# A change to a kernel

A Trainium2 kernel in Tile. Each change is traced through the code before it is run; then its result is given, and at the end why.

## The inputs

From the reference program:

~~~python
D_MODEL = 1024
BATCH = 1
SEQ = 2048
DEPTH = 1
CONV_WIDTH = 256
CONV_GROUPS = 4
DW_CONV_LEN = 31
GDN_HEADS = 4
GDN_HEAD_DIM = 64
GDN_WIDTH = GDN_HEADS * GDN_HEAD_DIM
GDN_SHORT_CONV = 4
GDN_CHUNK = 64
DIFF_HEADS = 4
DIFF_QK_DIM = 64
DIFF_V_DIM = 2 * DIFF_QK_DIM
DIFF_WIDTH = DIFF_HEADS * DIFF_V_DIM
MIX_WIDTH = CONV_WIDTH + GDN_WIDTH + DIFF_WIDTH
ATTN_BLOCK = 128
D_FF = -(-(8 * D_MODEL) // (3 * 256)) * 256
RMS_EPS = 1e-6
LN_EPS = 1e-5
IN_CONV = 2 * CONV_WIDTH
IN_GDN_QKV = 3 * GDN_WIDTH
IN_GDN_Z = GDN_WIDTH
IN_GDN_AB = 2 * GDN_HEADS
IN_DIFF_QK = DIFF_HEADS * 2 * DIFF_QK_DIM
IN_DIFF_V = DIFF_WIDTH
SPLIT_1 = IN_CONV
SPLIT_2 = SPLIT_1 + IN_GDN_QKV
SPLIT_3 = SPLIT_2 + IN_GDN_Z
SPLIT_4 = SPLIT_3 + IN_GDN_AB
SPLIT_5 = SPLIT_4 + IN_DIFF_QK
SPLIT_6 = SPLIT_5 + IN_DIFF_QK
IN_WIDTH = SPLIT_6 + IN_DIFF_V
kernel_name = 'hymba_style_conv_gdn_diffattn_block'
_first_inputs = setup_inputs
_narrow_inputs = setup_inputs
~~~

The reference program's inputs, by name, type and shape:

~~~text
x: float32 [1, 2048, 1024]
norm1_g: float32 [1, 1024]
w_in: float32 [1, 1024, 3080]
conv_dw_w: float32 [1, 31, 256]
conv_dw_b: float32 [1, 256]
conv_ln_g: float32 [1, 256]
conv_ln_b: float32 [1, 256]
gdn_conv_w: float32 [1, 4, 768]
gdn_a_log: float32 [1, 4]
gdn_dt_bias: float32 [1, 4]
gdn_norm_w: float32 [1, 64]
diff_lambda: float32 [1, 4, 64]
diff_subln_w: float32 [1, 128]
w_out: float32 [1, 1024, 1024]
norm2_g: float32 [1, 1024]
w_ffn_in: float32 [1, 1024, 5632]
w_ffn_out: float32 [1, 2816, 1024]
final_norm_g: float32 [1024]
~~~

## The kernel

This version passes the check below. Parts that the changes do not touch are left out, as marked.

~~~python
from contextlib import ExitStack
import numpy as np
import concourse.bass as bass
import concourse.tile as tile
from concourse import mybir
from concourse.masks import make_identity
from concourse._compat import with_exitstack
F32 = mybir.dt.float32
F32R = mybir.dt.float32r
AF = mybir.ActivationFunctionType
ALU = mybir.AluOpType
AX = mybir.AxisListType
PSUM = bass.MemoryType.PSUM
DRAM = bass.MemoryType.DRAM
P = 128
S = 2048
D = 1024
KD = D // P
U = 512
NU = S // U
TU = U // P
IN_W = 3080
H = 4
C = 64
DFF = 2816
NF = DFF // P
WS = 1024
SLOPES = [2.0 ** (-2 * (i + 1)) for i in range(H)]
NEG = -1e30
COL_CONV = 0
COL_QKV = 512
COL_Z = 1280
COL_DQ = 1544
COL_DK = 2056
COL_DV = 2568
def bcast(ap, n):
    return ap.unsqueeze(len(ap.shape)).to_broadcast(list(ap.shape) + [n])
@with_exitstack
def body(ctx: ExitStack, tc: tile.TileContext, x, norm1_g, w_in, conv_dw_w, conv_dw_b,
         conv_ln_g, conv_ln_b, gdn_conv_w, gdn_a_log, gdn_dt_bias, gdn_norm_w, diff_lambda,
         diff_subln_w, w_out, norm2_g, w_ffn_in, w_ffn_out, final_norm_g, out, dbg=None):
    nc = tc.nc
    V, G, A, T = nc.vector, nc.gpsimd, nc.scalar, nc.tensor
    dbg = dbg or {}
    xf = x.rearrange("b s d -> (b s) d")
    of = out.rearrange("b s d -> (b s) d")
    dram = ctx.enter_context(tc.tile_pool(name="dram", bufs=1, space=DRAM))
    yT = dram.tile([D, S], F32, name="yT", tag="yT")
    qs = dram.tile([2, H, P, S], F32, name="qs", tag="qs")
    ks = dram.tile([2, H, P, S], F32, name="ks", tag="ks")
    vs = dram.tile([2, S, 512], F32, name="vs", tag="vs")
    xp = dram.tile([U, D], F32, name="xp", tag="xp")
    zd = dram.tile([S, 256], F32, name="zd", tag="zd")
    gL = [dram.tile([H, U, C], F32, name=f"gL{u}", tag=f"gL{u}") for u in range(NU)]
    gT = [dram.tile([2, 2, H, 8, 32, 32], F32, name=f"gT{u}", tag=f"gT{u}") for u in range(NU)]
    const = ctx.enter_context(tc.tile_pool(name="const", bufs=1))
    ident = const.tile([P, P], F32, name="ident", tag="ident")
    make_identity(nc, ident)
    def cst(shape, name):
        return const.tile(shape, F32, name=name, tag=name)
    nhalf = cst([P, 32], "nhalf")
    V.memset(nhalf, -0.5)
    magic = float(0x5F3759DF)
    def rsqrt_v(pool, name, x, n):
        y = pool.tile([P, n], F32, name=f"{name}y", tag=f"rsy{n}", bufs=1)
        t = pool.tile([P, n], F32, name=f"{name}t", tag=f"rst{n}", bufs=1)
        yi, ti = y.bitcast(mybir.dt.int32), t.bitcast(mybir.dt.int32)
        V.tensor_scalar(ti, x.bitcast(mybir.dt.int32), 1, None, op0=ALU.logical_shift_right)
        V.tensor_scalar(yi, ti, -1.0, magic, op0=ALU.mult, op1=ALU.add)
        for _ in range(3):
            V.scalar_tensor_tensor(t, y, -0.5, y, op0=ALU.mult, op1=ALU.mult)
            V.tensor_tensor(t, t, x, op=ALU.mult)
            V.scalar_tensor_tensor(y, t, 1.5, y, op0=ALU.add, op1=ALU.mult)
        return y
    def rsqrt(out_, in_, n):
        G.tensor_tensor(out_, in_, nhalf[:, :n], op=ALU.pow)
    wpool = ctx.enter_context(tc.tile_pool(name="wpool", bufs=1))
    wcount = [0]
    def hp(n=4000):
        return tc.high_priority(offset=n)
    split = {}
    def load_w(src, a, b, key=None):
        i = wcount[0]
        wcount[0] += 1
        n = a * b
        w = wpool.tile([P, 2, WS], F32R, name=f"wp{i}", tag="wp", bufs=3)
        if key in split:
            with hp():
                nc.sync.dma_start(w[:, :, :n].bitcast(F32), split[key])
        else:
            raw = wpool.tile([P, WS], F32, name=f"wr{i}", tag="wraw", bufs=2)
            with hp():
                nc.sync.dma_start(raw[:, :n].rearrange("p (a b) -> p a b", a=a), src)
                for q in (slice(0, n // 2), slice(n // 2, n)):
                    A.copy(w[:, 0, q], raw[:, q])
                    G.tensor_tensor(w[:, 1, q], raw[:, q], w[:, 0, q].bitcast(F32), op=ALU.subtract)
            if key is not None:
                d = split[key] = dram.tile([P, 2, n], F32, name=f"ws{i}", tag=f"ws{i}")
                nc.sync.dma_start(d, w[:, :, :n].bitcast(F32))
        return tuple(w[:, l, :n].rearrange("p (a b) -> p a b", a=a) for l in range(2))
    def w_in_pieces(c0, n):
        v = w_in[0].rearrange("(k p) c -> p k c", p=P)
        ks_ = ((0, 4), (4, 8)) if n <= 256 else ((0, 3), (3, 6), (6, 8))
        return [(a, load_w(v[:, a:b, c0:c0 + n], b - a, n, ("i", c0, a))) for a, b in ks_]
    def w_col_piece(w, c0):
        key = ("i", c0) if w is w_in else None
        return load_w(w[0].rearrange("(k p) c -> p k c", p=P)[:, :, c0:c0 + P], KD, P, key)
    def mm3(ps, lh, ll, rh, rl, start, stop):
        T.matmul(ps, lhsT=lh, rhs=rh, start=start, stop=False)
        T.matmul(ps, lhsT=lh, rhs=rl, start=False, stop=False)
        T.matmul(ps, lhsT=ll, rhs=rh, start=False, stop=stop)
    class Rot:
        def __init__(self, shape, dt, *slots):
            self.shape, self.dt, self.slots, self.i = shape, dt, list(slots), 0
        def add(self, *slots):
            self.i = len(self.slots)
            self.slots += slots
        def __call__(self, name, shape=None):
            pool, tag = self.slots[self.i % len(self.slots)]
            self.i += 1
            return pool.tile(self.shape if shape is None else shape, self.dt if shape is None else F32, name=name,
                             tag=tag, bufs=1)
    def slots(pool, tag, n):
        return [(pool, f"{tag}{i}") for i in range(n)]
    def bank(*b):
        return Rot([P, 512], F32, *b)
    class Views:
        def __init__(self, dt, *parts):
            self.dt, self.parts, self.i = dt, parts, 0
        def __call__(self, name):
            v = self.parts[self.i % len(self.parts)]
            self.i += 1
            return v if self.dt is F32 else v.bitcast(self.dt)
    gctx = ctx.enter_context(ExitStack())
    gd = gctx.enter_context(tc.tile_pool(name="gd", bufs=1, side="right"))
    ps_sc = gctx.enter_context(tc.tile_pool(name="ps_sc", bufs=1, space=PSUM, side="right"))
    ps_mm = ctx.enter_context(tc.tile_pool(name="ps_mm", bufs=1, space=PSUM))
    mmt = bank(*slots(ps_mm, "mm", 2))
    p1b = ctx.enter_context(tc.tile_pool(name="p1b", bufs=1))
    p1ctx = ExitStack()
    p1 = p1ctx.enter_context(tc.tile_pool(name="p1", bufs=1))
    p1bctx = ExitStack()
    ps_tp = p1bctx.enter_context(tc.tile_pool(name="ps_tp", bufs=2, space=PSUM))
    ps_ga = p1bctx.enter_context(tc.tile_pool(name="ps_ga", bufs=1, space=PSUM))
    ps_ca = p1bctx.enter_context(tc.tile_pool(name="ps_ca", bufs=1, space=PSUM))
    x0 = [p1b.tile([P, D], F32, name=f"x1_0_{tt}", tag=f"x1{tt}") for tt in range(2)]
    xq = gd.tile([P, 3, D], F32, name="x1_0_2", tag="qtok", bufs=2)
    x0 += [xq[:, i] for i in range(2)]
    g1b = xq[:, 2]
    g1r = p1.tile([KD, P], F32, name="g1r", tag="cc")
    with hp(20000):
        nc.sync.dma_start(x0[0], xf[0:P, :])
        nc.sync.dma_start(g1b, norm1_g.to_broadcast([P, D]))
    for tt in range(1, TU):
        with hp(20000 if tt == 1 else 3000):
            nc.sync.dma_start(x0[tt], xf[tt * P:(tt + 1) * P, :])
    nc.sync.dma_start(g1r, norm1_g.rearrange("o (k p) -> (o k) p", p=P))
    g1T = cst([P, KD], "g1T")
    stg = p1.tile([40, 256], F32, name="stg", tag="pr")
    nc.sync.dma_start(stg[0:31, 0:256], conv_dw_w[0])
# ... lines 161 to 163 left out
    stq = gd.tile([4, 768], F32, name="stq", tag="L")
# ... lines 165 to 167 left out
    nw = cst([P, 1], "nw")
    nc.sync.dma_start(nw[0:64, :], gdn_norm_w.rearrange("o e -> e o"), allow_slow_non_contiguous=True)
    nc.sync.dma_start(nw[64:128, :], gdn_norm_w.rearrange("o e -> e o"), allow_slow_non_contiguous=True)
    alog = cst([P, H], "alog")
    nc.sync.dma_start(alog, gdn_a_log.to_broadcast([P, H]))
    dtb = cst([P, H], "dtb")
    nc.sync.dma_start(dtb, gdn_dt_bias.to_broadcast([P, H]))
    nea = cst([P, H], "nea")
    A.activation(nea, alog, AF.Exp)
# ... lines 177 to 183 left out
    G.affine_select(triu, bones, pattern=[[1, P]], compare_op=ALU.is_ge, fill=0.0, base=0,
                    channel_multiplier=-1)
# ... lines 186 to 196 left out
    V.memset(Sbd, 0.0)
    X64 = cst([P, H, TU, C], "X64")
    V.memset(X64, 0.0)
    hist4 = cst([P, 6, 3], "hist4")
    V.memset(hist4, 0.0)
    hist30 = cst([P, 2, 30], "hist30")
    V.memset(hist30, 0.0)
    def tpt(name):
        return ps_tp.tile([P, 512], F32, name=name, tag="tp")
    def sct_(name):
        return ps_sc.tile([P, 512], F32, name=name, tag="sc")
    def ln1(u):
        xts = list(x0) if u == 0 else []
        for tt in range(TU if u else 0):
            xt = p1b.tile([P, D], F32, name=f"x1_{u}_{tt}", tag=f"x1{tt % 2}")
            nc.scalar.dma_start(xt, xf[u * U + tt * P:u * U + (tt + 1) * P, :])
            xts.append(xt)
        hts = [(p1, p1b)[u % 2 == 0].tile([P, 2, 4, U], F32R, name=f"ht{u}_{g}", tag=f"ht{g}") for g in range(2)]
        for tt in range(TU):
            xt = xts[tt]
            ss = p1.tile([P, 1], F32, name=f"nss{u}_{tt}", tag="nss", bufs=2)
            s2 = p1.tile([P, 2], F32, name=f"ns2{u}_{tt}", tag="ns2", bufs=2)
            for g in range(2):
                xg, sq = xt[:, g * 512:(g + 1) * 512], hts[g][:, 0, :, tt * P:(tt + 1) * P]
                if u == 0 and g == 1:
                    V.tensor_tensor_reduce(out=sq, in0=xg.rearrange("p (k t) -> p k t", k=4),
# ... lines 223 to 250 left out
    def x_tile8(ps, hts, piece):
        wh, wl = piece
        for k in range(KD):
            g, kk = k // 4, k % 4
            mm3(ps, wh[:, k, :], wl[:, k, :], hts[g][:, 0, kk, :], hts[g][:, 1, kk, :], k == 0, k == KD - 1)
    def y_tile(ps, hts, pieces, tt):
        ts_ = slice(tt * P, (tt + 1) * P)
        for k0, (wh, wl) in pieces:
            for i in range(wh.shape[1]):
                k = k0 + i
                g, kk = k // 4, k % 4
                mm3(ps, hts[g][:, 0, kk, ts_], hts[g][:, 1, kk, ts_], wh[:, i, :], wl[:, i, :], k == 0, k == KD - 1)
    def gdn_conv(u, ps, ft, qtok):
        ut = p1.tile([P, 3 + U], F32, name=f"ut{u}_{ft}", tag="ut", bufs=2)
# ... lines 265 to 268 left out
        c = p1.tile([P, U], F32, name=f"cc{u}_{ft}", tag="cc")
# ... lines 270 to 272 left out
        tp = tpt(f"gtp{u}_{ft}")
        A.activation(tp, c, AF.Tanh, scale=0.5)
        V.scalar_tensor_tensor(ut[:, 0:U], tp, 1.0, c, op0=ALU.add, op1=ALU.mult)
        for tt in range(TU):
            T.transpose(tp[:, tt * P:(tt + 1) * P], ut[:, tt * P:(tt + 1) * P], ident)
        A.copy(qtok[:, :, ft * P:(ft + 1) * P], tp.rearrange("p (t c) -> p t c", t=TU))
    def sm(u, name, n=16, bufs=1):
        return gd.tile([P, n], F32, name=f"{name}{u}", tag=name, bufs=bufs)
    def v3(t):
        return t.rearrange("p (t h) -> p t h", h=H)
    def gdn_gates(u, abt):
        aa, e, s, y, g, be = (sm(u, n) for n in ("aa", "se", "ssx", "sy", "sg", "be"))
# ... lines 285 to 287 left out
        V.tensor_tensor(ab_, ab_, aa, op=ALU.min)
# ... lines 289 to 291 left out
        V.tensor_tensor(s, s, e, op=ALU.mult)
        V.tensor_tensor(y, s, s, op=ALU.mult)
# ... lines 294 to 296 left out
        V.scalar_tensor_tensor(p, p, 1.0, s, op0=ALU.add, op1=ALU.mult)
        V.tensor_scalar_max(aa, aa, 0.0)
        V.scalar_tensor_tensor(p, p, 2.0, aa, op0=ALU.mult, op1=ALU.add)
        V.tensor_tensor(v3(g), v3(p), nea.unsqueeze(1).to_broadcast([P, TU, H]), op=ALU.mult)
        A.activation(v3(be), abt[:, :, 4:8], AF.Tanh, scale=0.5)
        V.tensor_scalar(be, be, 0.5, 0.5, op0=ALU.mult, op1=ALU.add)
# ... lines 303 to 305 left out
        tp = tpt(f"gcs{u}")
# ... lines 307 to 315 left out
        return dict(g=v3(g), be=v3(be), G=v3(Gc), E1=v3(E1), Ek=v3(Ek),
                    EGL=EGL.rearrange("p (t h c) -> p t h c", h=H, c=2))
    def gdn_decays(u, sc):
        L = sc["L"] = gd.tile([P, H, TU, C], F32, name=f"L{u}", tag="L")
        QKT = sc["QKT"] = gd.tile([P, H, TU, C], F32, name=f"Q{u}", tag="QKT", bufs=2)
        def m4(m):
            return m.unsqueeze(1).unsqueeze(1).to_broadcast([P, 2, H, C])
        for t0 in range(0, TU, 2):
            t2 = slice(t0, t0 + 2)
            tg = gd.tile([P, 2, H, C], F32, name=f"tg{u}_{t0}", tag="dd")
            V.tensor_tensor(tg, m4(mT), bcast(sc["g"][:, t2, :], C), op=ALU.mult)
            gr = ps_ga.tile([P, 512], F32, name=f"gr{u}_{t0}", tag="ga")
            T.matmul(gr, lhsT=bones, rhs=tg.rearrange("p t h c -> p (t h c)"), start=True, stop=True)
            bm = gd.tile([P, 2, H, C], F32, name=f"bm{u}_{t0}", tag="tg")
            G.tensor_tensor(bm, m4(mN), bcast(sc["be"][:, t2, :], C), op=ALU.mult)
            Lt, Qt = (d_[:, :, t2, :].rearrange("p h t c -> p t h c") for d_ in (L, QKT))
            V.tensor_tensor(Qt, gr.rearrange("p (t h c) -> p t h c", t=2, h=H), bcast(sc["G"][:, t2, :], C),
                            op=ALU.subtract)
# ... lines 334 to 339 left out
    def gdn_scales(u, qtok, sc):
        ss = gd.tile([P, TU, 8], F32, name=f"gss{u}", tag="gss")
        for tt in range(TU):
# ... lines 343 to 355 left out
        V.tensor_tensor(c2[:, :, 4:8], sc["be"], sc["E1"], op=ALU.mult)
        V.tensor_tensor(c2[:, :, 4:8], c2[:, :, 4:8], rk, op=ALU.mult)
        V.tensor_tensor(c3[:, :, 0:4], sc["Ek"], rk, op=ALU.mult)
        V.tensor_scalar_mul(c3[:, :, 4:8], sc["be"], -0.5)
        sc.update(c1=c1, c2=c2, c3=c3)
    def gdn_unit(u, qtok, sc):
        L, QKT = sc["L"], sc["QKT"]
        def qkh(tt):
            return qtok[:, tt, 0:512].rearrange("p (h d) -> p h d", d=C)
        for tt in range(TU):
            pr = p1.tile([P, 8, C], F32, name=f"pr{u}_{tt}", tag="pr")
            V.tensor_tensor(pr, qkh(tt), bcast(sc["c1"][:, tt, :], C), op=ALU.mult)
            kq1 = p1.tile([P, 2, 2, P], F32, name=f"kq1_{u}_{tt}", tag="kq1")
# ... lines 369 to 374 left out
            for hp in range(2):
                kk = ps_ga.tile([P, 512], F32, name=f"kk{u}_{tt}_{hp}", tag="ga")
# ... lines 377 to 386 left out
        Lg = gd.tile([64, 32, 32], F32, name=f"Lg{u}", tag="Lg")
        Tt = gd.tile([64, 32, 32], F32, name=f"Tt{u}", tag="Tt")
# ... lines 389 to 393 left out
        for j in range(31):
            n = 31 - j
            tm = gd.tile([64, 256], F32, name=f"tm{u}_{j}", tag="tg")
# ... lines 397 to 403 left out
        T1 = gd.tile([P, H, TU, 32], F32, name=f"T1_{u}", tag="Lg")
# ... lines 405 to 419 left out
        ys = gd.tile([P, TU * H, 32], F32, name=f"ys{u}", tag="dd")
        for r0 in (0, 64):
            A.copy(ys[r0:r0 + 32], yp[r0:r0 + 32, :].rearrange("p (h x) -> p h x", x=32))
        wp = sct_(f"wp{u}")
# ... lines 424 to 431 left out
        def scan_in(tt):
            pg_ = gd.tile([P, 8, C], F32, name=f"prg{u}_{tt}", tag="prg")
            V.tensor_tensor(pg_, qkh(tt), bcast(sc["c2"][:, tt, :], C), op=ALU.mult)
            kdv = gd.tile([P, 8, C], F32, name=f"kd{u}_{tt}", tag="kd", bufs=2)
            G.tensor_tensor(kdv, qtok[:, tt, 256:768].rearrange("p (h d) -> p h d", d=C),
                            bcast(sc["c3"][:, tt, :], C), op=ALU.mult)
            WQ = gd.tile([P, 2, 256], F32, name=f"kq2_{u}_{tt}", tag="kq2", bufs=2)
            zr = gd.tile([P, 256], F32, name=f"zr{u}_{tt}", tag="zr", bufs=2)
            nc.scalar.dma_start(zr, zd[u * U + tt * P:u * U + (tt + 1) * P, :])
            return pg_, kdv, WQ, zr
        def scan_tr(tt, ch, pg_, WQ, ps):
            cs = slice(ch * C, ch * C + C)
            for h in range(H):
                T.matmul(ps[h % 2 * C:h % 2 * C + C, 256 + h // 2 * C:256 + h // 2 * C + C], lhsT=pg_[cs, 4 + h, :],
                         rhs=X64[cs, h, tt, :], start=True, stop=True, skip_group_check=True)
            T.transpose(ps[:, 384:512], pg_[:, 2 * ch:2 * ch + 2, :].rearrange("p h d -> p (h d)"), ident)
            A.copy(WQ[:, ch, :], ps[:, 256:512])
# ... lines 449 to 451 left out
        for tt in range(TU):
            _, kdv, WQ, zr = nin
            op = ps_sc.tile([P, 512], F32, name=f"op{u}_{tt}", tag="o")
            for ch in range(2):
# ... lines 456 to 467 left out
                vn = gd.tile([P, 256], F32, name=f"vn{u}_{tt}_{ch}", tag="vn")
# ... lines 469 to 484 left out
            os_ = gd.tile([P, H, C], F32, name=f"os{u}_{tt}", tag="os")
# ... lines 486 to 488 left out
            so = gd.tile([P, H], F32, name=f"so{u}_{tt}", tag="so")
# ... lines 490 to 494 left out
            tp = ps_sc.tile([P, 512], F32, name=f"ot{u}_{tt}", tag="o")
# ... lines 496 to 498 left out
            yg = gd.tile([P, 2, P], F32, name=f"yg{u}_{tt}", tag="yg", bufs=2)
# ... lines 500 to 502 left out
    def conv_taps(u, hc):
        acc2 = gd.tile([P, 2, U], F32, name=f"ca{u}", tag="ca")
        for ct in range(2):
            acc = ps_ca.tile([P, U], F32, name=f"cp{u}_{ct}", tag="cp")
            for j in range(31):
                w, hj = cwT[:, ct, j:j + 1], hc[:, ct, j:j + U]
                if j == 0:
                    V.tensor_scalar(acc, hj, w, cwT[:, ct, 31:32], op0=ALU.mult, op1=ALU.add)
                else:
                    V.scalar_tensor_tensor(acc2[:, ct, :] if j == 30 else acc, hj, w, acc, op0=ALU.mult, op1=ALU.add)
        return acc2
    def conv_ln(u, acc2):
        def pst(name):
            return (tpt if u < NU - 1 else mmt)(name)
        for tt in range(TU):
# ... lines 518 to 521 left out
            st = gd.tile([P, 6], F32, name=f"cst{u}_{tt}", tag="cst", bufs=2)
            V.bn_stats(st, tp[:, 0:256])
            mv = gd.tile([P, 2], F32, name=f"cmv{u}_{tt}", tag="cmv", bufs=2)
            V.bn_aggr(mv, st)
            rs_ = gd.tile([P, 1], F32, name=f"crs{u}_{tt}", tag="crs", bufs=2)
            V.tensor_scalar_add(rs_, mv[:, 1:2], 1e-5)
            rsqrt(rs_, rs_, 1)
            xn = gd.tile([P, 256], F32, name=f"cxn{u}_{tt}", tag="cxn", bufs=2)
# ... lines 530 to 535 left out
        for ct in range(2):
            yl = acc2[:, ct, :]
            ty = gd.tile([P, U], F32, name=f"cy{u}_{ct}", tag="cm", bufs=CMB)
# ... lines 539 to 541 left out
    CMB = 1
    HT = {0: ln1(0)}
    tp = tpt("tpg")
# ... lines 545 to 547 left out
        tp = tpt(f"tpc{ct}")
        T.transpose(tp[:, 0:34], stg[0:34, ct * P:(ct + 1) * P], ident[0:34, 0:34])
        V.tensor_copy(cwT[:, ct, :], tp[:, 0:34])
    tp = tpt("tpq")
    for ft in range(6):
# ... lines 553 to 556 left out
    QT, SC = {}, {}
    DP = 500
    PB = (1, 5)
    GP = 500
    CP = 1000
    SP = 6000
    def gdn_in(u):
        hts = HT[u]
        pc = w_in_pieces(COL_Z, 264)
        abt = gd.tile([P, TU, 8], F32, name=f"abt{u}", tag="abt")
        for tt in range(TU):
            ps = mmt(f"mz{u}_{tt}")
            y_tile(ps[:, 0:264], hts, pc, tt)
            zs = gd.tile([P, 256], F32, name=f"zs{u}_{tt}", tag="zs", bufs=2)
# ... lines 571 to 579 left out
        qtok = QT[u] = gd.tile([P, TU, 768], F32, name=f"qtok{u}", tag="qtok", bufs=2)
        for ft in range(6):
# ... lines 582 to 588 left out
    def conv_in(u):
        hts = HT[u]
        hc = gd.tile([P, 2, 30 + U], F32, name=f"hc{u}", tag="hc")
# ... lines 592 to 604 left out
    def attn_qk(u):
        hts, tok = HT[u], slice(u * U, (u + 1) * U)
        for (col, dst, scl) in ((COL_DQ, qs, 0.125), (COL_DK, ks, 1.0)):
            for h in range(H):
# ... lines 609 to 611 left out
                qh = p1.tile([P, U], F32R, name=f"qh{u}_{col}_{h}", tag="qe", bufs=QEB)
                ql = p1.tile([P, U], F32R, name=f"ql{u}_{col}_{h}", tag="qe", bufs=QEB)
# ... lines 614 to 622 left out
    def attn_v(u):
        hts = HT[u]
        for gi_ in range(2):
            pc = w_in_pieces(COL_DV + 256 * gi_, 256)
            for t2 in range(0, TU, 2):
# ... lines 628 to 630 left out
                qe = [p1.tile([P, 2, 256], F32R, name=f"ve{u}_{gi_}_{t2}_{l}", tag="qe", bufs=QEB) for l in range(2)]
# ... lines 632 to 639 left out
    QEB = 2
# ... lines 641 to 645 left out
    lv = gd.tile([P, 4, C], F32, name="lv", tag="os")
    nc.sync.dma_start(lv.rearrange("p a b -> p (a b)"),
                      diff_lambda.rearrange("o a b -> o (a b)").to_broadcast([P, 4 * C]))
    lp = gd.tile([P, 2, C], F32, name="lp", tag="vn")
    V.tensor_tensor(lp, lv[:, 0::2, :], lv[:, 1::2, :], op=ALU.mult)
    le = cst([P, 2], "le")
    V.tensor_reduce(le, lp, axis=AX.X, op=ALU.add)
# ... lines 653 to 655 left out
    def dists(n):
        t = AT["dm"](f"dm{n}")
        G.iota(t, pattern=[[1, n]], base=-(n - P), channel_multiplier=-1, allow_small_or_imprecise_dtypes=True)
        G.affine_select(t, t, pattern=[[-1, n]], compare_op=ALU.is_ge, fill=NEG, base=n - P, channel_multiplier=1)
        return t
    def attn_scores(h, i, c, qq, kt_, ls, sps):
        W = (i + 1) * P
# ... lines 663 to 698 left out
    def attn_pair(h, j, qq, kt_, vt):
        ptile = []
        ls = AT["ls"](f"ls{h}_{j}")
        for b_, i in enumerate((2 * j, 2 * j + 1)):
            W = (i + 1) * P
# ... lines 704 to 755 left out
        on = AT["on"](f"on{h}_{j}")
# ... lines 757 to 760 left out
        G.tensor_tensor(so, so, l2, op=ALU.add)
# ... lines 762 to 764 left out
        t2 = tot(f"t2{h}_{j}")
# ... lines 766 to 787 left out
    def load_q(h, j):
        qq = []
        for c in range(2):
            q = AT["qq"](f"qq{h}_{j}_{c}")
            for r in range(2):
                nc.sync.dma_start(q[r * C:r * C + C].bitcast(F32),
                                  qs[:, h, c * C:c * C + C, j * 256:(j + 1) * 256].rearrange("l p t -> p l t"))
            qq.append(q)
        return qq
    def attn_unit(u):
        for h in range(H):
            kts, vts = load_kv(h, u)
            for j in (2 * u, 2 * u + 1):
                f = yield from attn_pair(h, j, load_q(h, j), kts, vts)
                yield from attn_finish(*f)
    def run(gen):
        while True:
            try:
                next(gen)
            except StopIteration as e:
                return e.value
    def f3(t):
        return t.rearrange("p (l t) -> p l t", l=2)
    def f4(t):
        return t.rearrange("p (l t c) -> p l t c", l=2, t=4)
    def cut(t, n, m):
        return [t[:, i * n:(i + 1) * n] for i in range(m)]
    def small(take):
        return {n: take(w, m) for n, w, m in (("ls", 4, 4), ("mx", 6, 6), ("rl", 1, 4), ("aso", 2, 2), ("al2", 2, 2))}
    AT = {}
    HALF = U
    CV = {}
    for step in ("I0 C0 G0 V0 N1 K0 L0 I1 G1 N2 C1 L1 K1 V1 I2 G2 C2 N3 K2 I3 G3 L2 C3 V2 A0 K3 V3 L3").split():
# ... lines 821 to 825 left out
        elif what == "G":
            with hp(GP):
                gdn_unit(u, QT[u], SC[u])
        elif what == "K":
# ... lines 830 to 836 left out
        else:
            p1bctx.close()
            ps0 = ctx.enter_context(tc.tile_pool(name="ps0", bufs=1, space=PSUM, reuse_waits="tile"))
            b0 = slots(ps0, "b0", 4)
            sct, ptt, tot, pot = (bank(b) for b in b0)
            E0, W0 = (p1b.tile([P, 4096], F32, name=f"arena{g}", tag=f"ht{g}") for g in range(2))
            X0, X1 = (p1b.tile([P, D], F32, name=f"arenx{g}", tag=f"x1{g}") for g in range(2))
            Ep, Wp = cut(E0, 1024, 4), cut(W0, 1024, 4)
            Eq = [e[:, 512:1024] for e in Ep]
            AT.update(e0=Views(F32, *(e[:, 0:512] for e in Ep)), dm=Views(F32, Eq[0]), ob=Views(F32, *cut(Eq[1], 256, 2)),
                      e1=Views(F32, *Eq[2:4]), on=Views(F32, *(f3(c_) for c_ in cut(X0[:, 0:512], 256, 2))),
                      vv=Views(F32R, f4(Wp[0])), kk=Views(F32R, *cut(Wp[1], 512, 2)), pp=Views(F32R, f3(Wp[2])),
                      qq=Views(F32R, *(f3(c_) for c_ in cut(Wp[3], 512, 2) + cut(X1, 512, 2))))
            so_ = [0]
            def take(w, m):
                o = so_[0]
                so_[0] += w * m
                vs_ = cut(X0[:, 512 + o:], w, m)
                return Views(F32, *([v.rearrange("p (a b) -> p a b", a=2) for v in vs_] if w == 4 else vs_))
            AT.update(small(take))
            dm = dists(U)
            run(attn_unit(0))
    p1ctx.close()
    if dbg.get("stop") == 1:
# ... lines 861 to 866 left out
    at = p2ctx.enter_context(tc.tile_pool(name="at", bufs=1, reuse_waits="tile"))
    sct, ptt, pot = bank(b0[0], b0[2]), bank(b0[1], (ps_mm, "mm0")), bank(b0[3])
    tot = ptt
    HALF = 1024
    X1 = p1b.tile([P, D], F32, name="arenx2", tag="x11")
    AT.update(e0=Views(F32, *Ep), e1=Views(F32, X0, X1), vv=Views(F32R, *(f4(w) for w in Wp)),
              kk=Rot([P, HALF], F32R, *slots(at, "kk", 4)), qq=Rot([P, 2, 256], F32R, *slots(at, "qq", 4)),
              pp=Rot([P, 2, 512], F32R, *slots(at, "pp", 2)), dm=Rot([P, S], F32, (at, "dm")),
              ob=Rot([P, 256], F32, *slots(at, "ob", 2)), on=Rot([P, 2, P], F32, *slots(at, "on", 2)))
    sn = iter(range(9))
    AT.update(small(lambda w, m: Rot([P, 2, 2] if w == 4 else [P, w], F32, *slots(at, f"sm{next(sn)}", m))))
    dm = dists(S)
    q0 = gd.tile([P, 3, 2, U], F32R, name="hy012", tag="qtok", bufs=2)
    hy = [q0[:, k] for k in range(3)] + [gd.tile([P, 2, U], F32R, name="hy3", tag="QKT", bufs=2)]
    hx = Rot([P, U], F32, (gd, "Tt"), (gd, "Lg"), (gd, "L"))
    hyr = Rot([P, U], F32, (gd, "dd"), (gd, "tg"))
    hp1 = bank((ps_mm, "mm1"))
    for k in range(4):
        yr = hyr(f"hyr{k}")
        nc.sync.dma_start(yr, yT[k * P:(k + 1) * P, 0:U])
        A.copy(hy[k][:, 0], yr)
        G.tensor_tensor(hy[k][:, 1], yr, hy[k][:, 0].bitcast(F32), op=ALU.subtract)
    for hf in range(2):
        cs = slice(hf * 512, hf * 512 + 512)
        pcs = [load_w(w_out[0, e2 * 256:(e2 + 1) * 256, cs].rearrange("(k p) c -> p k c", p=P), 2, 512)
               for e2 in range(2)]
        for tt in range(TU):
            xt = hx(f"hx{hf}_{tt}")
            nc.sync.dma_start(xt, xf[tt * P:(tt + 1) * P, cs])
            ps = hp1(f"hp{hf}_{tt}")
            for k in range(4):
                wh, wl = pcs[k // 2]
                ts_ = slice(tt * P, (tt + 1) * P)
                mm3(ps, hy[k][:, 0, ts_], hy[k][:, 1, ts_], wh[:, k % 2, :], wl[:, k % 2, :], k == 0, k == 3)
            V.tensor_tensor(xt, xt, ps, op=ALU.add)
            nc.sync.dma_start(xp[tt * P:(tt + 1) * P, cs], xt)
    gctx.close()
    p3ctx = ctx.enter_context(ExitStack())
    pa = p3ctx.enter_context(tc.tile_pool(name="pa", bufs=1, side="right", reuse_waits="tile"))
    psr = p3ctx.enter_context(tc.tile_pool(name="psr", bufs=1, space=PSUM, side="right", reuse_waits="tile"))
    br = slots(psr, "br", 2) + [(ps_mm, "mm1")]
    gut, dnt, t3t = bank(br[2], br[0]), bank(br[1]), bank(br[2], *br[0:2])
    ytt = Rot([P, 2, 4, U], F32R, *slots(pa, "h3", 2))
    h3t = Rot([P, 2, 4, U], F32R, *slots(pa, "h3", 2))
    x2t = Rot([P, D], F32, *slots(pa, "x2", 4))
    xnt = Rot([P, D], F32, *slots(pa, "xn", 2))
    yrt = Rot([P, U], F32, *slots(pa, "yr", 2))
    ftt = Rot([P, U], F32, *slots(pa, "ft", 2))
    act = Rot([P, 2, U], F32R, *slots(pa, "ac", 4))
    sqj = Rot([P, U], F32, (pa, "sqj"))
    def gain(name, g):
        t = act(name, [P, D])
        nc.sync.dma_start(t, g.to_broadcast([P, D]))
        return t
    def half_square(xt, hf, s2):
        jk = sqj("sqj")
        A.activation(jk, xt[:, hf * 512:(hf + 1) * 512], AF.Square, accum_out=s2[:, hf:hf + 1])
    def row_rsqrt(s2):
        ss = s2[:, 0:1]
        V.tensor_scalar(ss, ss, s2[:, 1:2], 1.0 / D, op0=ALU.add, op1=ALU.mult)
        V.tensor_scalar_add(ss, ss, 1e-6)
        rsqrt(ss, ss, 1)
        return ss
    def norm2(u, x2, s2s, hts, t3t):
        g2b = gain(f"g2b{u}", norm2_g)
        for tt in range(TU):
            xt = x2[tt]
            xn = xnt(f"x3n{u}_{tt}")
            ss = row_rsqrt(s2s[tt])
            for g in range(2):
                cs = slice(g * 512, g * 512 + 512)
                V.scalar_tensor_tensor(xn[:, cs], xt[:, cs], ss, g2b[:, cs], op0=ALU.mult, op1=ALU.mult)
                yield 0.43
                tp = t3t(f"x3t{u}_{tt}_{g}")
                for k in range(4):
                    T.transpose(tp[:, k * P:(k + 1) * P], xn[:, (4 * g + k) * P:(4 * g + k + 1) * P], ident)
                tv = tp.rearrange("p (k t) -> p k t", k=4)
                hv = hts[g][:, 0, :, tt * P:(tt + 1) * P]
                lv_ = hts[g][:, 1, :, tt * P:(tt + 1) * P]
                A.copy(hv, tv)
                V.tensor_tensor(lv_, tv, hv.bitcast(F32), op=ALU.subtract)
    def load_unit(u):
        yts = []
        for g in range(1 if u == 0 else 0, 2):
            yt = ytt(f"yt{u}_{g}")
            for k in range(4):
                yr = yrt(f"yr{u}_{g}_{k}")
                nc.sync.dma_start(yr, yT[(g * 4 + k) * P:(g * 4 + k + 1) * P, u * U:(u + 1) * U])
                A.copy(yt[:, 0, k, :], yr)
                G.tensor_tensor(yt[:, 1, k, :], yr, yt[:, 0, k, :].bitcast(F32), op=ALU.subtract)
            yts.append(yt)
        x2 = []
        for tt in range(TU):
            xt = x2t(f"x2_{u}_{tt}")
            nc.sync.dma_start(xt, xp[tt * P:(tt + 1) * P, :] if u == 0 else xf[u * U + tt * P:u * U + (tt + 1) * P, :])
            x2.append(xt)
        return yts, x2
    def out_proj(u, yts, x2, s2s, na):
        es = range(2 if u == 0 else 0, 4)
        for hf in range(2):
            for t0 in range(0, TU, na):
                pss = [gut(f"po3_{u}_{hf}_{tt}") for tt in range(t0, t0 + na)]
                for e2 in es:
                    wh, wl = load_w(w_out[0, e2 * 256:(e2 + 1) * 256, hf * 512:(hf + 1) * 512].rearrange(
                        "(k p) c -> p k c", p=P), 2, 512)
                    yt = yts[e2 // 2 - es[0] // 2]
                    for tt in range(t0, t0 + na):
                        for k in range(2):
                            kk = (e2 % 2) * 2 + k
                            ts_ = slice(tt * P, (tt + 1) * P)
                            yield 0.65
                            mm3(pss[tt - t0], yt[:, 0, kk, ts_], yt[:, 1, kk, ts_], wh[:, k, :],
                                wl[:, k, :], e2 == es[0] and k == 0, e2 == 3 and k == 1)
                for tt in range(t0, t0 + na):
                    xs_ = x2[tt][:, hf * 512:(hf + 1) * 512]
                    V.tensor_tensor(xs_, xs_, pss[tt - t0], op=ALU.add)
                    half_square(x2[tt], hf, s2s[tt])
    def x_tile8g(ps, hts, piece):
        wh, wl = piece
        for k in range(KD):
            yield 0.65
            g, kk = k // 4, k % 4
            mm3(ps, wh[:, k, :], wl[:, k, :], hts[g][:, 0, kk, :], hts[g][:, 1, kk, :], k == 0, k == KD - 1)
    def up(u, hts, f0, nf):
        acts = []
        for f in range(f0, f0 + nf):
            pg = gut(f"pg{u}_{f}")
            yield from x_tile8g(pg, hts, w_col_piece(w_ffn_in, f * P))
            pu = gut(f"pu{u}_{f}")
            yield from x_tile8g(pu, hts, w_col_piece(w_ffn_in, DFF + f * P))
            t_ = ftt(f"ft{u}_{f}")
            A.activation(t_, pg, AF.Tanh, scale=0.5)
            V.scalar_tensor_tensor(t_, t_, 1.0, pg, op0=ALU.add, op1=ALU.mult)
            V.scalar_tensor_tensor(t_, t_, 0.5, pu, op0=ALU.mult, op1=ALU.mult)
            ac = act(f"ac{u}_{f}")
            A.copy(ac[:, 0], t_)
            V.tensor_tensor(ac[:, 1], t_, ac[:, 0].bitcast(F32), op=ALU.subtract)
            acts.append(ac)
        return acts
    def w_down(f0, nf, hf):
        return [load_w(w_ffn_out[0, r0 * P:r0 * P + 256, hf * 512:(hf + 1) * 512].rearrange("(k p) c -> p k c", p=P), 2, 512)
                for r0 in range(f0, f0 + nf, 2)]
    def down(u, x2, acts, f0, nf, pcs, hf, tt):
        pd = dnt(f"pd{u}_{f0}_{hf}_{tt}")
        ts_ = slice(tt * P, (tt + 1) * P)
        for f in range(nf):
            yield 0.65
            wh, wl = pcs[f // 2]
            mm3(pd, acts[f][:, 0, ts_], acts[f][:, 1, ts_], wh[:, f % 2, :], wl[:, f % 2, :], f == 0, f == nf - 1)
        xs_ = x2[tt][:, hf * 512:(hf + 1) * 512]
        V.tensor_tensor(xs_, xs_, pd, op=ALU.add)
    def final(u, xt, tt, fgb):
        xo = xnt(f"xo{u}_{tt}")
        s2 = pa.tile([P, 2], F32, name=f"xos{u}_{tt}", tag="nss", bufs=4)
        for hf in range(2):
            half_square(xt, hf, s2)
        V.scalar_tensor_tensor(xo, xt, row_rsqrt(s2), fgb, op0=ALU.mult, op1=ALU.mult)
        nc.sync.dma_start(of[u * U + tt * P:u * U + (tt + 1) * P, :], xo)
    def last_final(xt, tt, fgb, downs):
        xo = xnt(f"xo{NU - 1}_{tt}")
        s2 = pa.tile([P, 2], F32, name=f"xos{NU - 1}_{tt}", tag="nss", bufs=4)
        cs = [slice(0, 512), slice(512, 1024)]
        for hf in range(2):
            run(downs[hf])
            half_square(xt, hf, s2)
            if hf == 0:
                V.tensor_tensor(xo[:, cs[0]], xt[:, cs[0]], fgb[:, cs[0]], op=ALU.mult)
        ss = row_rsqrt(s2)
        A.activation(xo[:, cs[0]], xo[:, cs[0]], AF.Copy, scale=ss)
        V.scalar_tensor_tensor(xo[:, cs[1]], xt[:, cs[1]], ss, fgb[:, cs[1]], op0=ALU.mult, op1=ALU.mult)
        r0 = (NU - 1) * U + tt * P
        for hf in range(2):
            nc.sync.dma_start(of[r0:r0 + P, cs[hf]], xo[:, cs[hf]])
    def start_unit(u, na, t3t):
        yts, x2 = load_unit(u)
        s2s = [pa.tile([P, 2], F32, name=f"x3s{u}_{tt}", tag="nss", bufs=4) for tt in range(TU)]
        yield from out_proj(u, yts, x2, s2s, na)
        hts = [h3t(f"h3_{u}_{g}") for g in range(2)]
        yield from norm2(u, x2, s2s, hts, t3t)
        return x2, hts
    def down_all(u, x2, acts, f0, nf):
        for hf in range(2):
            pcs = w_down(f0, nf, hf)
            for tt in range(TU):
                yield from down(u, x2, acts, f0, nf, pcs, hf, tt)
    def fin_gain(u):
        return gain(f"fgb{u}", final_norm_g.rearrange("(o d) -> o d", o=1))
    for u in range(1, NU):
        run(attn_unit(u))
    fgb = None
    x2, hts = run(start_unit(0, 2, t3t))
    for u in range(NU):
        last = u == NU - 1
        f0, ahead = 0, []
        sizes = [4, 4, 4, 4, 4, 2] if last else [2, 4, 4, 4, 4, 4]
        for gi_, nf in enumerate(sizes):
            if (u, gi_) == PB:
                p2ctx.close()
                pb = p3ctx.enter_context(tc.tile_pool(name="pb", bufs=1, reuse_waits="tile"))
                gut.add(b0[1], (ps_mm, "mm0"))
                dnt.add(b0[3])
                ytt = Rot([P, 2, 4, U], F32R, (p1b, "ht0"), (p1b, "ht1"))
                x2t.add(*slots(pb, "x2", 4))
                xnt.add((p1b, "x10"), (p1b, "x11"))
                yrt.add(*slots(pb, "yr", 2))
                act.add(*slots(pb, "ac", 4))
                t3t = bank(b0[0], b0[2])
                fgb = pb.tile([P, D], F32, name="fgb", tag="fgb")
                nc.sync.dma_start(fgb, final_norm_g.rearrange("(o d) -> o d", o=1).to_broadcast([P, D]))
            acts = ahead + run(up(u, hts, f0 + len(ahead), nf - len(ahead)))
            ahead = []
            if gi_ < len(sizes) - 1:
                if fgb is not None:
                    ahead = run(up(u, hts, f0 + nf, 1))
                run(down_all(u, x2, acts, f0, nf))
                f0 += nf
        if last:
            pcs = [w_down(f0, nf, hf) for hf in range(2)]
            for tt in range(TU):
                last_final(x2[tt], tt, fgb, [down(u, x2, acts, f0, nf, pcs[hf], hf, tt) for hf in range(2)])
        else:
            if fgb is not None:
                nxt = run(start_unit(u + 1, TU, t3t))
            run(down_all(u, x2, acts, f0, nf))
            fg = fin_gain(u) if fgb is None else fgb
            for tt in range(TU):
                final(u, x2[tt], tt, fg)
            x2, hts = nxt if fgb is not None else run(start_unit(u + 1, 2, t3t))
_INS = ['x', 'norm1_g', 'w_in', 'conv_dw_w', 'conv_dw_b', 'conv_ln_g', 'conv_ln_b', 'gdn_conv_w', 'gdn_a_log',
        'gdn_dt_bias', 'gdn_norm_w', 'diff_lambda', 'diff_subln_w', 'w_out', 'norm2_g', 'w_ffn_in', 'w_ffn_out',
        'final_norm_g']
def kernel(**inputs):
    import concourse.bacc as bacc
    from concourse.bass_utils import run_bass_kernel_spmd
    nc = bacc.Bacc("TRN2", target_bir_lowering=False, num_devices=1)
    arrays, args = {}, []
    for name in _INS:
        a = np.ascontiguousarray(inputs[name])
        arrays[f"in_{name}_dram"] = a
        args.append(nc.dram_tensor(f"in_{name}_dram", a.shape, mybir.dt.from_np(a.dtype), kind="ExternalInput").ap())
    args.append(nc.dram_tensor("out_0_dram", (1, S, D), F32, kind="ExternalOutput").ap())
    with tile.TileContext(nc, schedule_with_timeline_sim=True) as tc:
        body(tc, *args)
    r = run_bass_kernel_spmd(nc, [arrays], core_ids=[0])
    return r.results[0]["out_0_dram"]
~~~

## The check

Each version is built for the chip and then run in the instruction-level simulator with its race detector on. The run must end, and the outputs must be finite and agree with the reference within bounds. A version can fail by a data race, a semaphore race, a deadlock, NaN or inf, wrong values, a read of memory that it has not written, or a refusal by the build. The simulator fills memory that was never written with NaN and refuses most reads of bytes that still belong to an earlier tile. Tile gives a tile its slot at its first write; tiles of one tag take their slots in the order in which the code first writes them, while other ready work may be reordered; a deadlock over slots is found when the kernel is built.

## Change 1, to the kernel above

~~~diff
--- before.py
+++ after.py
@@ -50,6 +50,8 @@
     ks = dram.tile([2, H, P, S], F32, name="ks", tag="ks")
     vs = dram.tile([2, S, 512], F32, name="vs", tag="vs")
     xp = dram.tile([U, D], F32, name="xp", tag="xp")
+    xr = dram.tile([2, U, D], F32, name="xr", tag="xr")
+    ad = dram.tile([2, NF, P, 2, U], F32, name="ad", tag="ad")
     zd = dram.tile([S, 256], F32, name="zd", tag="zd")
     gL = [dram.tile([H, U, C], F32, name=f"gL{u}", tag=f"gL{u}") for u in range(NU)]
     gT = [dram.tile([2, 2, H, 8, 32, 32], F32, name=f"gT{u}", tag=f"gT{u}") for u in range(NU)]
@@ -79,11 +81,16 @@
     def hp(n=4000):
         return tc.high_priority(offset=n)
     split = {}
-    def load_w(src, a, b, key=None):
+    def split_w(wh, wl, raw):
+        with hp():
+            A.copy(wh, raw)
+            G.tensor_tensor(wl, raw, wh.bitcast(F32), op=ALU.subtract)
+    def load_w(src, a, b, key=None, w=None):
         i = wcount[0]
         wcount[0] += 1
         n = a * b
-        w = wpool.tile([P, 2, WS], F32R, name=f"wp{i}", tag="wp", bufs=3)
+        if w is None:
+            w = wpool.tile([P, 2, WS], F32R, name=f"wp{i}", tag="wp", bufs=3)
         if key in split:
             with hp():
                 nc.sync.dma_start(w[:, :, :n].bitcast(F32), split[key])
@@ -126,7 +133,10 @@
         return Rot([P, 512], F32, *b)
     class Views:
         def __init__(self, dt, *parts):
-            self.dt, self.parts, self.i = dt, parts, 0
+            self.dt, self.parts, self.i = dt, list(parts), 0
+        def add(self, *parts):
+            self.i = len(self.parts)
+            self.parts += parts
         def __call__(self, name):
             v = self.parts[self.i % len(self.parts)]
             self.i += 1
@@ -908,14 +918,16 @@
     gut, dnt, t3t = bank(br[2], br[0]), bank(br[1]), bank(br[2], *br[0:2])
     ytt = Rot([P, 2, 4, U], F32R, *slots(pa, "h3", 2))
     h3t = Rot([P, 2, 4, U], F32R, *slots(pa, "h3", 2))
-    x2t = Rot([P, D], F32, *slots(pa, "x2", 4))
+    x2A = pa.tile([P, 4096], F32, name="x2A", tag="x2A")
+    x2t = Views(F32, *cut(x2A, D, 4))
     xnt = Rot([P, D], F32, *slots(pa, "xn", 2))
     yrt = Rot([P, U], F32, *slots(pa, "yr", 2))
     ftt = Rot([P, U], F32, *slots(pa, "ft", 2))
-    act = Rot([P, 2, U], F32R, *slots(pa, "ac", 4))
+    acA = pa.tile([P, 4096], F32, name="acA", tag="acA")
+    act = Views(F32R, *(f3(c_) for c_ in cut(acA, D, 4)))
     sqj = Rot([P, U], F32, (pa, "sqj"))
     def gain(name, g):
-        t = act(name, [P, D])
+        t = const.tile([P, D], F32, name=name, tag="X64")
         nc.sync.dma_start(t, g.to_broadcast([P, D]))
         return t
     def half_square(xt, hf, s2):
@@ -1055,10 +1067,9 @@
         run(attn_unit(u))
     fgb = None
     x2, hts = run(start_unit(0, 2, t3t))
-    for u in range(NU):
-        last = u == NU - 1
+    for u in range(2):
         f0, ahead = 0, []
-        sizes = [4, 4, 4, 4, 4, 2] if last else [2, 4, 4, 4, 4, 4]
+        sizes = [2, 4, 4, 4, 4, 4]
         for gi_, nf in enumerate(sizes):
             if (u, gi_) == PB:
                 p2ctx.close()
@@ -1066,10 +1077,12 @@
                 gut.add(b0[1], (ps_mm, "mm0"))
                 dnt.add(b0[3])
                 ytt = Rot([P, 2, 4, U], F32R, (p1b, "ht0"), (p1b, "ht1"))
-                x2t.add(*slots(pb, "x2", 4))
+                x2B = pb.tile([P, 4096], F32, name="x2B", tag="x2B")
+                x2t.add(*cut(x2B, D, 4))
                 xnt.add((p1b, "x10"), (p1b, "x11"))
                 yrt.add(*slots(pb, "yr", 2))
-                act.add(*slots(pb, "ac", 4))
+                acB = pb.tile([P, 4096], F32, name="acB", tag="acB")
+                act.add(*(f3(c_) for c_ in cut(acB, D, 4)))
                 t3t = bank(b0[0], b0[2])
                 fgb = pb.tile([P, D], F32, name="fgb", tag="fgb")
                 nc.sync.dma_start(fgb, final_norm_g.rearrange("(o d) -> o d", o=1).to_broadcast([P, D]))
@@ -1080,18 +1093,176 @@
                     ahead = run(up(u, hts, f0 + nf, 1))
                 run(down_all(u, x2, acts, f0, nf))
                 f0 += nf
-        if last:
-            pcs = [w_down(f0, nf, hf) for hf in range(2)]
-            for tt in range(TU):
-                last_final(x2[tt], tt, fgb, [down(u, x2, acts, f0, nf, pcs[hf], hf, tt) for hf in range(2)])
-        else:
-            if fgb is not None:
-                nxt = run(start_unit(u + 1, TU, t3t))
+        if u == 0:
             run(down_all(u, x2, acts, f0, nf))
-            fg = fin_gain(u) if fgb is None else fgb
+            fg = fin_gain(u)
             for tt in range(TU):
                 final(u, x2[tt], tt, fg)
-            x2, hts = nxt if fgb is not None else run(start_unit(u + 1, 2, t3t))
+            x2, hts = run(start_unit(u + 1, 2, t3t))
+    def keep(s_, x2s):
+        for tt in range(TU):
+            nc.sync.dma_start(xr[s_, tt * P:(tt + 1) * P, :], x2s[tt])
+    x2n, hts = run(start_unit(2, TU, t3t))
+    keep(0, x2n)
+    x2t.i = 4
+    yts, x2n = load_unit(3)
+    s2s = [pa.tile([P, 2], F32, name=f"x3s3_{tt}", tag="ns3", bufs=4) for tt in range(TU)]
+    run(out_proj(3, yts, x2n, s2s, 2))
+    keep(1, x2n)
+    g2b = gain("g2b3", norm2_g)
+    run(down_all(1, x2, acts, f0, nf))
+    for tt in range(TU):
+        final(1, x2[tt], tt, fgb)
+    B11, B21 = hts
+    T1, T2 = (f4(t).bitcast(F32R) for t in (acA, acB))
+    B22 = pa.tile([P, 2, 4, U], F32R, name="B22", tag="x2A")
+    T3, T4 = (p1b.tile([P, 2, 4, U], F32R, name=f"T{3 + g}", tag=f"ht{g}") for g in range(2))
+    def two(t):
+        return t.rearrange("p (k t) -> p k t", k=4)
+    def operands(tt):
+        ts_ = slice(tt * P, (tt + 1) * P)
+        xt, xn = x2n[tt], xnt(f"x3n3_{tt}")
+        ss = row_rsqrt(s2s[tt])
+        tv = []
+        for g in range(2):
+            cs = slice(g * 512, g * 512 + 512)
+            V.scalar_tensor_tensor(xn[:, cs], xt[:, cs], ss, g2b[:, cs], op0=ALU.mult, op1=ALU.mult)
+            tp = t3t(f"x3t3_{tt}_{g}")
+            for k in range(4):
+                T.transpose(tp[:, k * P:(k + 1) * P], xn[:, (4 * g + k) * P:(4 * g + k + 1) * P], ident)
+            tv.append(two(tp))
+        def part(op, l):
+            return op[:, l, :, ts_]
+        def halves(op, t, eng):
+            A.copy(part(op, 0), t)
+            eng.tensor_tensor(part(op, 1), t, part(op, 0).bitcast(F32), op=ALU.subtract)
+        t1, t2, t3, t4 = (two(yrt(f"t{i}_{tt}")) for i in range(1, 5))
+        V.tensor_tensor(t1, tv[0], part(B11, 0).bitcast(F32), op=ALU.subtract)
+        V.tensor_tensor(t1, t1, part(B11, 1).bitcast(F32), op=ALU.subtract)
+        halves(T1, t1, G)
+        A.copy(t3, tv[0])
+        V.tensor_tensor(t3, tv[1], t3, op=ALU.subtract)
+        halves(B22, tv[1], V)
+        V.tensor_tensor(t2, tv[1], t1, op=ALU.subtract)
+        halves(T2, t2, G)
+        halves(T3, t3, V)
+        V.tensor_tensor(t4, part(B21, 0).bitcast(F32), t2, op=ALU.subtract)
+        V.tensor_tensor(t4, t4, part(B21, 1).bitcast(F32), op=ALU.add)
+        halves(T4, t4, G)
+    with hp(1500):
+        for tt in range(TU):
+            operands(tt)
+    w3 = [wpool.tile([P, 2, WS], F32R, name=f"w3_{i}", tag="wp", bufs=3) for i in range(3)]
+    wslot = Views(F32R, *(w[:, :, q:q + 512] for w in w3 for q in (0, 512)))
+    uraw = Rot([P, WS], F32, (p1b, "x10"), (p1b, "x11"))
+    vw = const.tile([P, 2, U], F32, name="vw", tag="X64")
+    upb = bank(br[2], br[0], b0[1], (ps_mm, "mm0"), br[1], b0[3])
+    stage = Views(F32R, *(f3(c_) for c_ in cut(x2B, D, 4)))
+    def block(src):
+        w = wslot("w")
+        split_w(w[:, 0], w[:, 1], src)
+        return w
+    def prod(ps, w, op, start, stop):
+        for k in range(4):
+            wh, wl = (w[:, l, k * P:(k + 1) * P] for l in range(2))
+            for i, (a, b) in enumerate(((wh, 0), (wh, 1), (wl, 0))):
+                T.matmul(ps, lhsT=a, rhs=op[:, b, k, :], start=start and k == 0 and i == 0,
+                         stop=stop and k == 3 and i == 2, skip_group_check=True)
+    def pair_raw(f):
+        raws = []
+        for c0, t in ((f * P, wpool.tile([P, WS], F32, name=f"rg{f}", tag="wraw", bufs=2)), (DFF + f * P, uraw(f"ru{f}"))):
+            with hp():
+                nc.sync.dma_start(t.rearrange("p (k c) -> p k c", k=KD),
+                                  w_ffn_in[0].rearrange("(k p) c -> p k c", p=P)[:, :, c0:c0 + P])
+            raws.append(t)
+        return raws
+    def first(f):
+        rg, ru = pair_raw(f)
+        a_ = upb(f"pA{f}")
+        prod(a_, block(rg[:, 0:512]), B11, True, False)
+        tmp = xnt2(f"a1c{f}")
+        a1 = tmp[:, 0:512]
+        A.copy(a1, a_)
+        prod(a_, block(rg[:, 512:1024]), B21, False, True)
+        return rg, ru, a_, tmp
+    xnt2 = Rot([P, D], F32, *slots(pa, "xn", 2))
+    def swiglu(s_, f, g, p_):
+        t_ = ftt(f"ft{s_}_{f}")
+        A.activation(t_, g, AF.Tanh, scale=0.5)
+        V.scalar_tensor_tensor(t_, t_, 1.0, g, op0=ALU.add, op1=ALU.mult)
+        V.scalar_tensor_tensor(t_, t_, 0.5, p_, op0=ALU.mult, op1=ALU.mult)
+        ac = stage(f"as{s_}_{f}")
+        A.copy(ac[:, 0], t_)
+        V.tensor_tensor(ac[:, 1], t_, ac[:, 0].bitcast(F32), op=ALU.subtract)
+        nc.sync.dma_start(ad[s_, f], ac.bitcast(F32))
+    nxt = first(0)
+    for f in range(NF):
+        rg, ru, a_, tmp = nxt
+        a1, c21 = tmp[:, 0:512], tmp[:, 512:1024]
+        v, w_ = vw[:, 0], vw[:, 1]
+        s1, s2_, s3, s4 = (yrt(f"s{i}_{f}") for i in range(1, 5))
+        g1, g2, u1, u2 = rg[:, 0:512], rg[:, 512:1024], ru[:, 0:512], ru[:, 512:1024]
+        with hp():
+            V.tensor_tensor(s1, u1, u2, op=ALU.add)
+            V.tensor_tensor(s2_, s1, g1, op=ALU.subtract)
+            V.tensor_tensor(s3, g1, u1, op=ALU.subtract)
+            V.tensor_tensor(s4, g2, s2_, op=ALU.subtract)
+        b_, d_ = upb(f"pB{f}"), upb(f"pD{f}")
+        prod(b_, block(s2_), T2, True, False)
+        V.tensor_tensor(v, a1, b_, op=ALU.add)
+        prod(d_, block(s1), T1, True, False)
+        prod(b_, block(s3), T3, False, False)
+        V.tensor_tensor(w_, a1, b_, op=ALU.add)
+        V.tensor_tensor(w_, w_, d_, op=ALU.add)
+        if f < NF - 1:
+            nxt = first(f + 1)
+        prod(d_, block(s4), B22, False, True)
+        V.tensor_tensor(v, v, d_, op=ALU.add)
+        prod(b_, block(u2), T4, False, True)
+        V.tensor_tensor(c21, a1, b_, op=ALU.add)
+        swiglu(1, f, v, w_)
+        swiglu(0, f, a_, c21)
+    all8 = bank(b0[0], b0[2], br[2], br[0], b0[1], (ps_mm, "mm0"), br[1], b0[3])
+    hw = [h.bitcast(F32).rearrange("p l k t -> p (l k t)").rearrange("p (q l n) -> p q l n", q=2, l=2) for h in hts]
+    wtail = [h[:, q].bitcast(F32R) for h in hw for q in range(2)]
+    x2C = pa.tile([P, 4096], F32, name="x2C", tag="x2A")
+    x2t = Views(F32, *cut(x2C, D, 4), *cut(x2B, D, 4))
+    for s_ in range(2):
+        u = 2 + s_
+        x2 = []
+        for tt in range(TU):
+            xt = x2t(f"x2d{u}_{tt}")
+            nc.sync.dma_start(xt, xr[s_, tt * P:(tt + 1) * P, :])
+            x2.append(xt)
+        pd = [[all8(f"pd{u}_{hf}_{tt}") for tt in range(TU)] for hf in range(2)]
+        late = []
+        for f in range(NF):
+            i = f if s_ == 0 else f - (NF - 4)
+            ac = act(f"ad{s_}_{f}")
+            nc.sync.dma_start(ac.bitcast(F32), ad[s_, f])
+            wh, wl = load_w(w_ffn_out[0, f * P:(f + 1) * P, :].rearrange("p (a b) -> p a b", a=2), 2, 512,
+                            w=wtail[i] if 0 <= i < 4 else None)
+            if s_ and f >= NF - 4:
+                late.append((f, ac, wh, wl))
+                continue
+            for tt in range(TU):
+                for hf in range(2):
+                    ts_ = slice(tt * P, (tt + 1) * P)
+                    mm3(pd[hf][tt], ac[:, 0, ts_], ac[:, 1, ts_], wh[:, hf, :], wl[:, hf, :], f == 0, f == NF - 1)
+        def down_end(tt, hf):
+            ts_ = slice(tt * P, (tt + 1) * P)
+            for f, ac, wh, wl in late:
+                yield 0
+                mm3(pd[hf][tt], ac[:, 0, ts_], ac[:, 1, ts_], wh[:, hf, :], wl[:, hf, :], False, f == NF - 1)
+            xs_ = x2[tt][:, hf * 512:(hf + 1) * 512]
+            V.tensor_tensor(xs_, xs_, pd[hf][tt], op=ALU.add)
+        for tt in range(TU):
+            if s_ == 0:
+                for hf in range(2):
+                    run(down_end(tt, hf))
+                final(u, x2[tt], tt, fgb)
+            else:
+                last_final(x2[tt], tt, fgb, [down_end(tt, hf) for hf in range(2)])
 _INS = ['x', 'norm1_g', 'w_in', 'conv_dw_w', 'conv_dw_b', 'conv_ln_g', 'conv_ln_b', 'gdn_conv_w', 'gdn_a_log',
         'gdn_dt_bias', 'gdn_norm_w', 'diff_lambda', 'diff_subln_w', 'w_out', 'norm2_g', 'w_ffn_in', 'w_ffn_out',
         'final_norm_g']
~~~

### Trace

1. The diff in order.
 - `xr` and `ad`: new DRAM tiles.
 - `split_w` is new; `load_w` gains `w=None`.
 - `Views` gains `add`, with a list for its parts.
 - `x2t` and `act` become views of 16 KiB tiles `x2A`, `acA` in `pa`; at PB, of `x2B`, `acB` in `pb`.
 - `gain` moves to the `const` tag `X64`.
 - The unit loop shrinks to u = 0, 1. Units 2 and 3 go through a seven-product scheme: `operands`, `first`, the loop over f, `swiglu`, and staging in `ad`.
 - A tail does the down projection with eight banks `all8`, `wtail` weights and `down_end`.

2. Space. Four `x2` slots of 4 KiB become one of 16 KiB, the same for `ac`, and the same again in `pb`. `B22` and `x2C` reuse tag `x2A`: 2·4·512·4 = 16384 bytes, equal to 4096·4. `T3`, `T4` reuse `ht0`/`ht1` at their size. `X64` is 4·4·64 = 1024 floats, as are the gains and `vw`. Only `ns3` is new, four [P,2] tiles. Growth is negligible.

3. Who holds `X64`? The order of first writes is `X64` itself, g2b0, fgb0, g2b1, g2b2, g2b3, vw. Each one's last reader (gdn, norm2(0), final(0), norm2(1), norm2(2), `operands`) is emitted before the next first write, so no slot cycle forms. Every caller of `act` now passes a name only, which matches `Views.__call__`.

4. Cursors. Unit 0 takes x2A parts 0–3, and unit 1 takes 4 mod 4, so 0–3 again. At PB `add` sets i = 4, so unit 2 takes x2B. Then `x2t.i = 4` sends unit 3 to x2B too. Does that destroy unit 2's residual? `keep(0, x2n)` copies it to `xr[0]` first, and norm2(2) has read it; these are overlapping accesses of one tile, so the overwrite is ordered behind them. Unit 1's x2 stays in x2A until `final(1,...)`, and only then is `B22` written.

5. Operand buffers at the hand-over. At (1,5) `act.add` sets i = 4, so the last four acts sit in acB. `down_all(1, x2, acts, f0, nf)` with f0 = 18, nf = 4 is emitted before `operands` writes T1 (acA) and T2 (acB). `B11, B21 = hts` are unit 2's h3 tiles; unit 1's were last read by `up(1, 18..21)`. T3/T4 follow out_proj(3), the last reader of yt3. `nss`: unit 2's s2s were read in norm2(2) before final(1) takes those slots; unit 3 uses `ns3`. Nothing is read before its writer.

6. `operands`. Shapes: `part` is [P,4,128], and `two(yrt)` is the same. The Trainium skill allows VectorE at most one PSUM tensor input and GpSimd none; the G calls take t1, t2, t4, all SBUF. The two `tp` tiles use b00 and b02, both free again for the next tt. The four yrt tiles cover all four slots whichever way the cursor starts.

7. Algebra, with A11 = g1, A12 = g2, A21 = u1, A22 = u2. Code: s1 = A21+A22, s2 = s1−A11, s3 = A11−A21, s4 = A12−s2; T1 = B12−B11, T2 = B22−T1, T3 = B22−B12, T4 = B21−T2.
 - a_ = A11B11 + A12B21 = gate of unit 2.
 - v = a1 + s2T2 + (s1T1 + s4B22).
 - w_ = a1 + s2T2 + s3T3 + s1T1.
 - c21 = a1 + s2T2 + s3T3 + A22T4.
 Spot check on v, coefficient of A11: B11 − T2 + B22: s4B22 gives +A11B22, s2T2 gives −A11(B22−B12+B11); the sum is B11 − B22 + B12 − B11 + B22 = B12. Right. c21, for A11: B11 − T2 + T3 = B11 − B22 + B12 − B11 + B22 − B12 = 0. For A22: T2 + T4 = B21. Both right. w_, A22: T2 + T1 = B22, right. `swiglu(1, f, v, w_)` and `swiglu(0, f, a_, c21)` match units 3 and 2.

8. Banks in the f loop. `upb` order: mm1, br0, b01, mm0, br1, b03. pA0, pB0, pD0 take slots 0–2, and pA1, pB1, pD1 take 3–5. pA2 (slot 0) is first written at f = 1, after `swiglu(0, 0, ...)` was emitted. At f = 21 no `first` is issued.
 Partial reads: `A.copy(a1, a_)` sits between a product with stop False and one with start False; likewise v and w_ read b_ midway. Is this legal? The Trainium skill says that a synchronised read of a partial sum is allowed; the later matmul writes without `first_mm` into bits still set, so it adds. One group per bank means no other start clears those bits. All carry `skip_group_check=True`. How strictly the builder takes such reads is not printed.

9. Rotations in the f loop. `xnt2` has two slots: tmp(f+1) is written midway through f and replaces tmp(f−1), whose last read is swiglu(0, f−1). `wraw` and `uraw` have two each: rg/ru(f+1) replace f−1. `wslot` gives six halves, each block consumed by the `prod` right after it; reuse is an ordinary write-after-read on a tile. s1..s4 of f+1 wait on the blocks of f. `v`, `w_` of f+1 wait for swiglu(1, f). Code order satisfies every slot, so no deadlock is seen. `a1` and `c21` are disjoint halves of tmp.

10. Weight layout: raw is "p (k c)" with k = 8, c = 128, so columns 0:512 are k 0–3, matching B11/B12, and `prod` takes `k*P` with `op[:, b, k, :]`. Right.

11. Tail banks: b00, b02, mm1, br0, b01, mm0, br1, b03, eight distinct. Each pass takes all eight; pass 2's starts wait on pass 1's adds. start at f = 0; stop at f = 21 in the loop for s_ = 0, in `down_end` for s_ = 1.

12. Tail weights. `wtail`: each h3 tile of 4096 floats gives two [2,1024] pieces, four in all. s_ = 0 uses i = f for 0–3, s_ = 1 uses f−18 for 18–21; negative i falls to None. B11/B21 are last read by `first(21)`, before. `load_w` with a=2, b=512 gives `wh[:, hf, :]` = output columns of half hf. The `late` list holds four acts out of eight views, so none is overwritten while still needed.

13. Tail data. `xr[s_]` and `ad[s_, f]` are written in full before being read, as tracked DRAM tiles. x2C starts after B22's last read, pass 2 uses x2B after the stage DMAs. With `late` empty, `down_end` still runs its add. `x2`, `pd`, `late` are read at run time with current values, since each generator is run in the same pass.

14. Names: `xnt2` is defined before `first(0)` is called; `hp` is not rebound at body level; `T1` in `gdn_unit` is local there. No unbound name is found.

15. Weighing: no fault was found. The riskiest new access is the mid-group PSUM read in `first` and of b_; `skip_group_check=True` with start False on the continuing products, in a bank of its own, closes it. Remaining risk lies in unprinted builder checks and the looser rounding of the seven-product sums. Forecast: it passes.

Verdict before the run: it passes the check (chance of passing: 80 in 100).

### Result

The version passed the check. It also gave the right result on a Trainium2 chip.

## Why change 1 passed

A near version deadlocked:

~~~text
DeadlockException: Deadlock detected!
Tile xos1_0_19821 (needed by I-19823, InstActivation from kernel.py::935) is waiting for a slot of tag 'nss' of pool 'pa' (bufs=4); all of that tag's slots are held by x3s3_0_19334, x3s3_1_19335, x3s3_2_19336, x3s3_3_19337.
Tile rg2_20242 (needed by I-20244, InstDMACopy from kernel.py::1175) is waiting for a slot of tag 'wraw' of pool 'wpool' (bufs=2); all of that tag's slots are held by rg0_20018, rg1_20108.
If the tiles on a line above must be live at the same time, raise bufs= for their tag or give some of them another tag.
  line 1278, in kernel: with tile.TileContext(nc, schedule_with_timeline_sim=True) as tc:
~~~

From that version to this one:

~~~diff
--- before.py
+++ after.py
@@ -928,5 +928,5 @@
     sqj = Rot([P, U], F32, (pa, "sqj"))
     def gain(name, g):
-        t = act(name).bitcast(F32).rearrange("p l t -> p (l t)")
+        t = const.tile([P, D], F32, name=name, tag="X64")
         nc.sync.dma_start(t, g.to_broadcast([P, D]))
         return t
@@ -1107,14 +1107,14 @@
     x2t.i = 4
     yts, x2n = load_unit(3)
-    s2s = [pa.tile([P, 2], F32, name=f"x3s3_{tt}", tag="nss", bufs=4) for tt in range(TU)]
+    s2s = [pa.tile([P, 2], F32, name=f"x3s3_{tt}", tag="ns3", bufs=4) for tt in range(TU)]
     run(out_proj(3, yts, x2n, s2s, 2))
     keep(1, x2n)
-    g2b = const.tile([P, D], F32, name="g2b3", tag="X64")
-    nc.sync.dma_start(g2b, norm2_g.to_broadcast([P, D]))
+    g2b = gain("g2b3", norm2_g)
     run(down_all(1, x2, acts, f0, nf))
     for tt in range(TU):
         final(1, x2[tt], tt, fgb)
     B11, B21 = hts
-    T1, T2, B22 = (f4(t).bitcast(F32R) for t in (acA, acB, x2A))
+    T1, T2 = (f4(t).bitcast(F32R) for t in (acA, acB))
+    B22 = pa.tile([P, 2, 4, U], F32R, name="B22", tag="x2A")
     T3, T4 = (p1b.tile([P, 2, 4, U], F32R, name=f"T{3 + g}", tag=f"ht{g}") for g in range(2))
     def two(t):
@@ -1226,5 +1226,6 @@
     hw = [h.bitcast(F32).rearrange("p l k t -> p (l k t)").rearrange("p (q l n) -> p q l n", q=2, l=2) for h in hts]
     wtail = [h[:, q].bitcast(F32R) for h in hw for q in range(2)]
-    x2t.i = 0
+    x2C = pa.tile([P, 4096], F32, name="x2C", tag="x2A")
+    x2t = Views(F32, *cut(x2C, D, 4), *cut(x2B, D, 4))
     for s_ in range(2):
         u = 2 + s_
~~~

The place where it could most easily have broken is the statistic slots in `pa`. Unit 3's `s2s` tiles are written in `out_proj(3, ...)` through `half_square`, but `operands` reads them only after `final(1, ...)`, which itself takes tag `nss`. The line that keeps it right is `tag="ns3", bufs=4`.

The near version had `tag="nss", bufs=4` there. Its message says so directly: `xos1_0` waits for `nss`, whose four slots are held by `x3s3_0` to `x3s3_3`. Those are released only after `V.scalar_tensor_tensor(xn[:, cs], ..., ss, ...)` in `operands`. That write needs an `xn` or `x10`/`x11` slot. The four `xo1` tiles of `final` rotate over these same slots and are first written earlier, yet each needs its `xos1` statistic. This link likely closes the cycle; the message does not print it.

The line about `rg2`, with `wraw` held by `rg0` and `rg1`, is likely a consequence: the f loop behind `operands` cannot advance. The rule, that tiles of one tag are first written in code order, is the builder's; the message shows the held slots. The `gain`, `B22` and `x2C` edits are not named by the message; whether any was needed alone is not run.

The trace in hindsight. The forecast was right. Step 5 decided it: unit 2's `nss` statistics are read in norm2(2) before `final(1, ...)` takes those slots, and "unit 3 uses `ns3`". It did not say what the shared tag would have done, and step 15 ranked the mid-group PSUM read as riskier. The recounts hold: 16384 bytes for `B22`, f0 = 18, seven blocks per f over six `wslot` halves, `upb` slot 0 for pA2, and the four-way algebra. Step 8 left the builder's view of mid-group reads open, and step 15 the rounding; the simulator pass settles both for the checker, and the reported chip run settles the result there. No step's finding rested on left-out lines.

To carry over. When a change moves the readers of a small multi-slot tag past another user of that tag, count who holds the slots at each first write. Check too whether the holders' last readers need slots that the waiting user must fill first.
